# A change to a kernel

A Trainium2 kernel in raw Bass. Each change is traced through the code before it is run; then its result is given, and at the end why.

## The inputs

From the reference program:

~~~python
D_MODEL = 1024
BATCH = 1
SEQ = 1024
DEPTH = 1
DEC_BATCH = 8
DEC_SEQ = 8
PAST_LEN = 1024
PAGE_SIZE = 128
HG_HEADS = 4
HG_DK = 128
HG_DV = 128
HG_KW = HG_HEADS * HG_DK
HG_WIDTH = HG_HEADS * HG_DV
HG_CHUNK = 32
FOX_HEADS = 8
FOX_DH = 64
FOX_WIDTH = FOX_HEADS * FOX_DH
Q_BLOCK = 128
D_FF = 4 * D_MODEL
N_BRANCH = 2
N_MOD = 6
RMS_EPS = 1e-6
SPLIT_SIZES = (HG_KW, HG_KW, HG_WIDTH, HG_WIDTH, FOX_WIDTH, FOX_WIDTH, FOX_WIDTH, FOX_HEADS, N_BRANCH * D_MODEL)
IN_COLS = sum(SPLIT_SIZES)
SPLIT_IDX = [int(i) for i in np.cumsum(SPLIT_SIZES)[:-1]]
kernel_name = "hybrid_hgrn2_fox_adaln_step"
_drawn_inputs = setup_inputs
def setup_inputs(seed: int = 0) -> dict:
    key = jax.random.key(seed)
    ks = jax.random.split(key, 32)
    f32 = jnp.float32
    def nrm(k, shape, scale):
        return jax.random.normal(k, shape, f32) * scale
    n_pages = PAST_LEN // PAGE_SIZE
    n_used = DEC_BATCH * n_pages
    n_phys = n_used + max(1, n_used // 4)
    page_table = jax.random.permutation(ks[0], n_phys)[:n_used].reshape(DEC_BATCH, n_pages).astype(jnp.int32)
    return {
        'x_prompt': nrm(ks[1], (BATCH, SEQ, D_MODEL), 1.0),
        'x_sample': nrm(ks[2], (DEC_BATCH, DEC_SEQ, D_MODEL), 1.0),
        'c_prompt': nrm(ks[3], (BATCH, D_MODEL), 1.0),
        'c_sample': nrm(ks[4], (DEC_BATCH, D_MODEL), 1.0),
        'cache_k': nrm(ks[5], (DEPTH, n_phys, PAGE_SIZE, FOX_HEADS, FOX_DH), 1.0),
        'cache_v': nrm(ks[6], (DEPTH, n_phys, PAGE_SIZE, FOX_HEADS, FOX_DH), 1.0),
        'cache_logf': jax.nn.log_sigmoid(2.0 + nrm(ks[7], (DEPTH, n_phys, PAGE_SIZE, FOX_HEADS), 1.0)),
        'state_hgrn': nrm(ks[8], (DEPTH, DEC_BATCH, HG_HEADS, HG_DK, HG_DV), 0.5),
        'page_table': page_table,
        'ada_w': nrm(ks[9], (DEPTH, D_MODEL, N_MOD * D_MODEL), 0.5 * D_MODEL ** -0.5),
        'ada_b': nrm(ks[10], (DEPTH, N_MOD * D_MODEL), 0.02),
        'norm_mix_pre': 1.0 + nrm(ks[11], (DEPTH, D_MODEL), 0.02),
        'norm_mix_post': 1.0 + nrm(ks[12], (DEPTH, D_MODEL), 0.02),
        'norm_mlp_pre': 1.0 + nrm(ks[13], (DEPTH, D_MODEL), 0.02),
        'norm_mlp_post': 1.0 + nrm(ks[14], (DEPTH, D_MODEL), 0.02),
        'w_in': nrm(ks[15], (DEPTH, D_MODEL, IN_COLS), D_MODEL ** -0.5),
        'hgrn_lower_bounds': nrm(ks[16], (DEPTH + 1, HG_KW), 0.1),
        'hgrn_onorm': 1.0 + nrm(ks[17], (DEPTH, HG_DV), 0.02),
        'fox_b_f': 2.0 + nrm(ks[18], (DEPTH, FOX_HEADS), 0.1),
        'w_br_h': nrm(ks[19], (DEPTH, HG_WIDTH, D_MODEL), HG_WIDTH ** -0.5),
        'w_br_f': nrm(ks[20], (DEPTH, FOX_WIDTH, D_MODEL), FOX_WIDTH ** -0.5),
        'w_out': nrm(ks[21], (DEPTH, D_MODEL, D_MODEL), D_MODEL ** -0.5),
        'w_mlp_up': nrm(ks[22], (DEPTH, D_MODEL, D_FF), D_MODEL ** -0.5),
        'w_mlp_down': nrm(ks[23], (DEPTH, D_FF, D_MODEL), D_FF ** -0.5),
    }
def setup_inputs(seed=0):
    import zlib
    import numpy as np
    out = dict(_drawn_inputs(seed))
    spreads = {}
    factors = {'norm_mix_pre': 2.936,
     'norm_mix_post': 62.491,
     'norm_mlp_pre': 80.337,
     'norm_mlp_post': 113.319,
     'hgrn_onorm': 23.368,
     'cache_v': 2.953,
     'cache_logf': 64.0,
     'cache_k': 3.017}
    for name, (base, spread) in spreads.items():
        noise = np.random.default_rng([zlib.crc32(name.encode()), seed]).standard_normal(out[name].shape)
        drawn = base * np.exp(spread * noise) if base else spread * noise
        out[name] = __import__('jax').numpy.asarray(drawn.astype(out[name].dtype))
    for name, factor in factors.items():
        out[name] = (out[name] * factor).astype(out[name].dtype)
    return out
~~~

## The kernel

This version passes the check below. Parts that the changes do not touch are left out, as marked.

~~~python
from contextlib import ExitStack
import concourse.bass as bass
from concourse import mybir
F32 = mybir.dt.float32
F32R = mybir.dt.float32r
BF16 = mybir.dt.bfloat16
I32 = mybir.dt.int32
ALU = mybir.AluOpType
ACT = mybir.ActivationFunctionType
AX = mybir.AxisListType.X
P = 128
NEG = -1e30
EPS = 1e-6
HG_CHUNK = 32
def build_layer(nc, x_prompt, x_sample, c_prompt, c_sample, cache_k, cache_v, cache_logf, state_hgrn, page_table,
# ... lines 16 to 20 left out
    NB, LS, _ = x_sample.shape
    TS = NB * LS
    T = L + TS
    KD = D // P
    NT = L // P
# ... lines 26 to 38 left out
    HS = TS // 4
    NHB = FF // (8 * P)
# ... lines 41 to 72 left out
    with ExitStack() as ctx:
# ... lines 74 to 86 left out
        with nc.sbuf_tensor("x_cols", [P, KD, T], F32) as x_cols:
# ... lines 88 to 90 left out
        with nc.sbuf_tensor("key_room", [P, 8, 512], F32) as key_room:
# ... lines 92 to 116 left out
        stat = sb("stat", [P, NT + 1])
# ... lines 118 to 124 left out
        with nc.sbuf_tensor("mix", [P, G + HH, T], F32) as mix:
# ... lines 126 to 128 left out
        with nc.sbuf_tensor("work_r", [P, WORK], F32R) as work_r:
            pass
        work = sb("work", [P, WORK])
        def cut_r(at, n, rows=P):
# ... lines 133 to 145 left out
        psum = ctx.enter_context(nc.psum_tensor("psum", [P, 8 * 512], F32))
        def bank(i, a=0, b=512, rows=P):
# ... lines 148 to 160 left out
        x_landed = [sem(f"x_landed{i}") for i in range(NT // 2)]
# ... lines 162 to 193 left out
        y_ready, y_sq, y_rstd, x1_ready, x1_sq, x1_rstd, rows_calc, rows_tr, rows_stored, rows_landed = map(
            sem, ("y_ready", "y_sq", "y_rstd", "x1_ready", "x1_sq", "x1_rstd", "rows_calc", "rows_tr", "rows_stored",
                  "rows_landed"))
        x_stored = [sem(f"x_stored{i}") for i in range(3)]
        h2_scaled, h2_raw, h2_hi, pool_zeroed, hg_prep = map(
            sem, ("h2_scaled", "h2_raw", "h2_hi", "pool_zeroed", "hg_prep"))
        fin_scaled, fin_stored, fin_sample, fin_eps, merged_split = map(
            sem, ("fin_scaled", "fin_stored", "fin_sample", "fin_eps", "merged_split"))
        mw_landed = [sem(f"mw_landed{i}") for i in range(2)]
        mw_summed, mw_hi, mw_lo, prod_done, act_cp, fin_first, dve_read, y_added = map(
            sem, ("mw_summed", "mw_hi", "mw_lo", "prod_done", "act_cp", "fin_first", "dve_read", "y_added"))
# ... lines 205 to 210 left out
        def phase_end(eng, me, k, wait=True):
# ... lines 212 to 363 left out
        def tokens_of(v, s):
# ... lines 365 to 369 left out
            return v.rearrange(spread, c=H)[..., H - HS:H]
# ... lines 371 to 375 left out
        def merged_home(d):
            return merged_new[0].rearrange("p (j c) -> p j c", c=2 * P) if d == KD - 2 else \
                token_spread(x_cols[:, d, :])[:, :, 0:2 * P]
# ... lines 379 to 402 left out
        NQ = 16 * NHB
        NF = 5
# ... lines 405 to 417 left out
        assert len(JOBS) == NQ
        def up_count(g, b, p):
            return 16 * g + 4 * b + p
        STEPS = [4 if kind == "U" else 7 for kind, g, b, p in JOBS]
        FIRST = [sum(STEPS[0:q]) for q in range(NQ + 1)]
        PRODUCTS = [(q, i) for q in range(NQ) for i in range(STEPS[q])]
        DOWN_NO = [sum(kind == "D" for kind, g, b, p in JOBS[0:q]) for q in range(NQ + 1)]
        EVICTED = [(q, i) for q in range(NQ) for i in range(4 if JOBS[q][0] == "U" else 7)]
        FIRST_BANK = FIRST
        def block_end(e):
            return FIRST[JOBS.index(("D", e // 16, e // 4 % 4, 3)) + 1]
        def finished_in(q):
            if q and JOBS[q - 1][0] == "U" and q - 1 != LAST_UP and JOBS[q][0] == "U":
                return JOBS[q - 1]
            if q > 4 and JOBS[q - 1][0] == "D" and JOBS[q][0] == "U":
                return JOBS[q - 5]
            return None
        LAST_UP = max(q for q in range(NQ) if JOBS[q][0] == "U")
        def act_evictions(q):
            return 4 * (q - DOWN_NO[q]) + DOWN_NO[q]
        def job_bank(m):
            return bank((4, 5, 2, 3, 0, 1)[m % 6], 0, H)
        def weight_of(n):
            q, i = PRODUCTS[n]
            raw = mw_raw[q % 2]
            if JOBS[q][0] == "U":
                return raw[:, i // 2, 4 * (i % 2):4 * (i % 2) + 4, :]
            return (raw[:, 0, 0:4, :], w_sum[0], w_sum[1], raw[:, 0, 4:8, :], w_sum[2], w_sum[3], raw[:, 1, 4:8, :])[i]
        A_DONE = JOBS.index(("D", 0, NHB - 1, 3)) + 1
        FIN_AT = [FIRST[A_DONE] + 2 * f for f in range(NF)]
        LAST_BANKS = [(4, 5, 2, 3, 0, 1)[(FIRST[NQ] - 1 - back) % 6] for back in range(6)]
        LATE = sorted((0, 2, 4), key=lambda at: -min(LAST_BANKS.index(at), LAST_BANKS.index(at + 1)))
        FIN_BANK = [[6, 6, 6, 6, 6], [6, LATE[0], LATE[1], LATE[2], 6]]
        fin_tok = [[words(at, 1024, rows=P if f < 4 else 2 * HS)
                    for f, at in enumerate((U_AT[2], 23680, 23680 + 4 * H, 26632, 51688))],
                   [words(U_AT[0] + 1024 * f, 1024, rows=P if f < 4 else 2 * HS) for f in range(NF)]]
# ... lines 454 to 459 stand in the diff
        def fin_rows(f):
            return P if f < 4 else 2 * HS
        def fin_psum(g, f):
            at = 512 * FIN_BANK[g][f]
            return psum[0:fin_rows(f), at:at + 1024]
        def pt_column(e, kb):
            low = (e // 2 + 1) // 2
            return 2048 + P * kb if kb < low else 2560 + P * (kb - low)
        def score_span(a, gg):
            n = P * (a // 2 + 1)
            if a < 2 and gg == 1:
                return 1536 + 512 * a, n
            return 1024 * (a % 2) + (0 if n <= 512 else 512 - n // 2), n
        def by_batch(ap):
            return ap.rearrange("p (b l) -> p b l", l=LS)
        def per_batch(v, d):
            return v[:, d, 1:NC].unsqueeze(2).broadcast_to([P, NB, LS])
        block = ctx.enter_context(nc.Block())
        @block.sync
        def _(sp):
            sp.dma_start(c_rows[0:KD, :], c_prompt[0].rearrange("(k p) -> k p", p=P)).then_inc(c_landed, 16)
            sp.dma_start(c_rows[KD:NC * KD, :], c_sample.rearrange("b (k p) -> (b k) p", p=P)).then_inc(c_landed, 16)
            for t in range(0, NT, 2):
                sp.dma_start(xall[:, t, :], xp_v[:, t, :]).then_inc(x_landed[t // 2], 16)
# ... lines 484 to 544 left out
            def load_x(s):
                src = xs_v if ORDER[s] == NT else xp_v[:, ORDER[s], :]
                sp.dma_start(x_tok[s % 3][0:token_rows(s), :], src).then_inc(x_landed[s % 3], 16)
# ... lines 548 to 558 left out
            for d in range(KD - 2):
                if d >= 3:
                    sp.wait_ge(x_landed[d % 3], 32 + 16)
                sp.dma_start(merged_home(d), merged_dram[d].rearrange("p (j c) -> p j c", c=2 * P))\
                    .then_inc(x_landed[d % 3], 16)
# ... lines 564 to 571 left out
            for v in range(3):
                load_rows(v, rows_p[v], rows_s[v], rows_landed)
                load_out(5 + v)
            def load_weights(q):
                kind, g, b, p = JOBS[q]
                if q >= 2:
                    sp.wait_ge(mw_lo, FIRST[q - 1])
# ... lines 579 to 586 left out
            def load_post2(g):
                sp.dma_start(post2_p[g].rearrange("p (d x) -> p d x", x=P),
                             rows_of[0, 3].unsqueeze(0).broadcast_to([P, KD, P])).then_inc(rows_landed, 16)
                for i in range(NB // 2):
                    sp.dma_start(post2_s[g][LS * i:LS * i + LS, :].rearrange("p (d x) -> p d x", x=P),
                                 rows_of[1 + 4 * g + i, 3].unsqueeze(0).broadcast_to([LS, KD, P]))\
                        .then_inc(rows_landed, 16)
            sp.wait_ge(w_lo_ready, U_OUT + KD)
            load_weights(0)
            for s in range(NT + 1):
                r = token_rows(s)
                if s == NT:
                    sp.wait_ge(y_ready, NT + 1)
                    load_weights(1)
                sp.wait_ge(x1_ready, s + 1)
                sp.dma_start(yp_v[:, ORDER[s], :] if r == P else ys_v, x_tok[s % 3][0:r, :]).then_inc(x_stored[s % 3], 16)
                if s + 3 < NT + 1:
                    sp.wait_ge(x_stored[s % 3], 16 * (s // 3 + 1))
                    sp.wait_ge(h2_scaled, s + 1)
                    load_x(s + 3)
            for q in range(2, NQ):
                load_weights(q)
                if q == A_DONE + 1:
                    sp.wait_ge(rows_stored, 64 + 32)
                    sp.wait_ge(prod_done, FIRST[A_DONE])
                    load_post2(0)
            sp.wait_ge(mw_lo, FIRST[NQ - 1])
            load_post2(1)
            def rows_out(g, f):
                return yp_v[:, 4 * g + fin_tile_at(g, f), :] if f < 4 else ys_v[2 * HS * g:2 * HS * (g + 1), :]
            for i in range(3):
# ... lines 618 to 627 stand in the diff
            pool.drain()
            pool.affine_select(out=ident[:, :], in_=ident[:, :], compare_op=ALU.not_equal, fill=1.0, base=0,
                               pattern=[[-1, P]], channel_multiplier=1)
            pool.drain().then_inc(consts, 1)
            pool.memset(causal_neg[:, :], 0.0)
            pool.memset(ones[:, :], 1.0)
            pool.memset(tile_mask[:, :], 1.0)
            pool.memset(chunk_mask_s[:, :], 1.0)
            pool.memset(batch_mask[:, :], 1.0)
            pool.memset(new_neg_room[:, :], NEG)
            pool.memset(not_after[:, :, :], 1.0)
            pool.memset(pick_cols[:, :], 0.0)
            pool.memset(neg_pick_s[:, :], 0.0)
            pool.memset(half[:, :], -0.5)
            pool.drain()
            pool.affine_select(out=causal_neg[:, :], in_=causal_neg[:, :], compare_op=ALU.is_ge, fill=NEG, base=0,
                               pattern=[[-1, P]], channel_multiplier=1)
            def keep(ap, base, pattern, mul, fill):
                pool.affine_select(out=ap, in_=ap, compare_op=ALU.is_ge, fill=fill, base=base, pattern=pattern,
                                   channel_multiplier=mul)
            def chunks_only(ap, n, c):
                v = ap.rearrange("p (a b) -> p a b", b=c)
                keep(ap, 0, [[1, n]], -1, 0.0)
                pool.drain()
# ... lines 652 to 672 left out
            for first, last, step in ((0, 4, 2), (4, NT + 1, 5)):
                pool.wait_ge(x_norm, step)
                nc.gpsimd.tensor_tensor(stat[:, first:last], stat[:, first:last], half[:, first:last], ALU.pow)\
# ... lines 676 to 741 left out
            with pool.Fori(0, HH) as h:
# ... lines 743 to 748 left out
                for c in (1, 0):
                    nc.gpsimd.tensor_tensor(to_end[:, :, c:c + 1], to_end[:, :, c + 1:c + 2], decay_of(c + 1), ALU.mult)
                    pool.drain()
                nc.gpsimd.tensor_tensor(tile_decay.unsqueeze(2), to_end[:, :, 0:1], decay_of(0), ALU.mult)
# ... lines 753 to 788 left out
            def rstd(cell, done):
                nc.gpsimd.tensor_scalar(cell, cell, EPS, None, ALU.add)
                pool.drain()
                nc.gpsimd.tensor_tensor(cell, cell, half[0:cell.shape[0], 0:1], ALU.pow).then_inc(done, 1)
            def y_scale(s):
                pool.wait_ge(y_sq, s + 1)
                rstd(stat[0:token_rows(s), s:s + 1], y_rstd)
# ... lines 796 to 802 left out
                                     (rows_p if r == P else rows_s)[2][0:r, :])
                pool.drain().then_inc(h2_raw, 1)
            pool.wait_ge(rows_landed, 16 * 3 * (NB + 1))
            for s in range(4):
                y_scale(s)
            for s in range(3):
                x1_scale(s)
            for s in range(3):
                add_shift(s)
            y_scale(4)
            for s in range(3, NT + 1):
                x1_scale(s)
                if s < NT:
                    add_shift(s)
                if s != 4 and s + (2 if s == 3 else 1) <= NT:
                    y_scale(s + (2 if s == 3 else 1))
            def sample_columns(g):
                pool.wait_ge(y_added, 4 * NHB * (g + 1) + g)
                for (upper, half), cell in CELL.items():
                    pool.tensor_copy(y_samples[:, 4 * upper:4 * upper + 4, half, :], yT[:, :, cell, H - HS:H])
                pool.drain().then_inc(fin_sample, 1)
            def fin_scale(g, f):
                pool.wait_ge(y_sq, NT + 1 + NF * g + f + 1)
                cell = stat[0:fin_rows(f), f:f + 1]
                nc.gpsimd.tensor_scalar(cell, cell, EPS, None, ALU.add).then_inc(fin_eps, 1)
                pool.wait_ge(fin_eps, NF * g + f + 1)
                nc.gpsimd.tensor_tensor(cell, cell, half[0:fin_rows(f), 0:1], ALU.pow).then_inc(y_rstd, 1)
            def fin_store(g, f):
                pool.wait_ge(fin_scaled, NF * g + f + 1)
                dst = yp_v[:, 4 * g + fin_tile_at(g, f), :] if f < 4 else ys_v[2 * HS * g:2 * HS * (g + 1), :]
                pool.dma_start(dst, fin_tok[g][f], accum_op=ALU.add)\
                    .then_inc(fin_first if g == 0 and f == 0 else fin_stored, 16)
            for i in range(3):
                pool.wait_ge(x_stored[i], 16 * (NT + 1) // 3)
            sample_columns(0)
            for f in range(NF):
                fin_scale(0, f)
                fin_store(0, f)
            sample_columns(1)
            fin_scale(1, 0)
            fin_scale(1, 1)
# ... lines 844 to 850 stand in the diff
            def hi(base, per, it, j):
                n, slot, landed = number(base, per, it, j)
                split_hi(act, n, slot, landed)
            for t in range(1, NT, 2):
                act.dma_start(xall[:, t, :], xp_v[:, t, :]).then_inc(x_landed[t // 2], 16)
            act.dma_start(xs_tile, xs_v).then_inc(xs_landed, 16)
            def rows(at, n, src):
                act.dma_start(vec_rows[at:at + n, :], src).then_inc(vecs_landed, 16)
            rows(V_AB, NM, ada_b[0].rearrange("(k p) -> k p", p=P))
            rows(V_N1, KD, norm_mix_pre[0].rearrange("(k p) -> k p", p=P))
            rows(V_P1, KD, norm_mix_post[0].rearrange("(k p) -> k p", p=P))
            rows(V_N2, KD, norm_mlp_pre[0].rearrange("(k p) -> k p", p=P))
            rows(V_P2, KD, norm_mlp_post[0].rearrange("(k p) -> k p", p=P))
            rows(V_ON, 1, hgrn_onorm)
            rows(V_L0, 2 * HH, hgrn_lower_bounds[0:2].rearrange("r (h p) -> (r h) p", p=P))
            act.dma_start(fox_b[:, :], fox_b_f.rearrange("a h -> h a")).then_inc(vecs_landed, 16)
            act.sem_inc(w_hi_ready, 1)
            act.wait_ge(dve_consts_ready, 1)
            act.wait_ge(vecs_tr, 1)
            ACTIVATE(c_act[:, :], bank(7, 0, NC * KD), ACT.Silu)
            ACTIVATE(c_pad[:, :, 0:NC], bank(7, 0, NC * KD).rearrange("p (c k) -> p k c", k=KD), ACT.Silu)
            act.drain().then_inc(c_ready, 1)
            for t in (0, 1, 2, 4, 6):
                if t % 2 == 0:
                    act.wait_ge(x_landed[t // 2], 32)
                ACTIVATE(junk, xall[:, t, :], ACT.Square, accum_out=stat[:, t:t + 1])
# ... lines 877 to 881 left out
            ACTIVATE(junk[0:TS, :], xs_tile, ACT.Square, accum_out=stat[0:TS, NT:NT + 1])
            act.wait_ge(x_norm, 3)
            act.drain().then_inc(x_norm, 1)
            for t in range(NT):
# ... lines 886 to 889 left out
                ACTIVATE(x_cols[:, :, P * t:P * t + P], psum[:, 1024 + 1024 * (t % 2):2048 + 1024 * (t % 2)]
# ... lines 891 to 896 left out
            for d in range(KD):
                ACTIVATE(h_hi[:, d, 0:L], x_cols[:, d, 0:L], ACT.Identity, scale=pre1[:, d, 0:1],
# ... lines 899 to 905 left out
            ACTIVATE(omlb[:, :], lb_diff[:, :], ACT.Sigmoid, scale=-1.0)
# ... lines 907 to 911 left out
            def log_forget():
                ACTIVATE(lf_a, lf_T, ACT.Abs, bias=fox_b[:, 0:1])
                act.drain()
                ACTIVATE(lf_a, lf_a, ACT.Exp, scale=-1.0)
# ... lines 916 to 923 left out
            def heads(it, first=False, last=False):
                for gg in range(2):
                    g = 2 * it + gg
                    for j, (dst, scale) in enumerate(((fkT, 1.0), (fqT, float(DH) ** -0.5), (fvT, 1.0))):
# ... lines 928 to 936 left out
                        ACTIVATE(dst, acc(slot), ACT.Copy, scale=scale)
                        for head in range(2):
# ... lines 939 to 942 left out
                            if j == 1:
                                for rows in (own, other):
                                    ACTIVATE(q_hi[head][rows, 0:L], acc(slot)[own, 0:L], ACT.Copy, scale=scale)
# ... lines 946 to 953 left out
                    for a in range(17):
                        if a and a % 2 == 0:
                            high_copy(a - 1)
                        if a < 16:
# ... lines 958 to 961 left out
                            ACTIVATE(probs[a % 2][:, 0:n], psum[:, at:at + n], ACT.Exp,
                                     bias=nmax[:, a % 2:a % 2 + 1], accum_out=sums[:, a:a + 1])
# ... lines 964 to 982 left out
            def sample(b, last=False):
                act.wait_ge(smax_ready, b + 1)
                ACTIVATE(sP, psum[:, 0:PAST + TS], ACT.Exp, bias=nmax[:, 0:1], accum_out=sums[:, 0:1])
# ... lines 986 to 997 left out
            with act.Fori(0, HH) as h:
                act.wait_ge(unit_done, 4 * h + (U_HG + 1))
                a0 = acc(U_HG % 2)
                ACTIVATE(hK, a0, ACT.Sigmoid, scale=-1.0)
# ... lines 1002 to 1005 left out
                ACTIVATE(hQ, acc((U_HG + 1) % 2), ACT.Copy, scale=float(DK) ** -0.5).then_inc(acc_read, 1)
# ... lines 1007 to 1011 left out
                ACTIVATE(hN, hB, ACT.Exp, scale=-1.0)
# ... lines 1013 to 1018 left out
                for t in range(NT + 1):
# ... lines 1020 to 1025 left out
                    ACTIVATE(hF[0:r, P * (t % 2):P * (t % 2) + P], h_otok[0:r, t, :],
                             ACT.Square, accum_out=h_ms[0:r, t:t + 1])
# ... lines 1028 to 1030 left out
            def merged_high(e):
# ... lines 1032 to 1034 left out
                if d < KD - 2:
                    act.wait_ge(x_landed[d % 3], 32 + 16 * (d // 3 + 1))
# ... lines 1037 to 1100 left out
            def token_squares(s, src, ready, cell, done):
                act.wait_ge(ready, s + 1)
                ACTIVATE(sq_out[0:token_rows(s), :], src, ACT.Square, scale=1.0 / 32.0, accum_out=cell)
                act.drain().then_inc(done, 1)
            def y_squares(s):
                r = token_rows(s)
                token_squares(s, psum[0:r, y_out(s):y_out(s) + 1024], y_ready, stat[0:r, s:s + 1], y_sq)
            def x1_squares(s):
                r = token_rows(s)
                token_squares(s, x_tok[s % 3][0:r, :], x1_ready, stat2[0:r, s:s + 1], x1_sq)
            def high_part(s):
                act.wait_ge(h_tr, NT + s + 1)
                src = h2_cols(s)
                if ORDER[s] == NT:
                    src = src.rearrange("p k (j c) -> p k j c", c=HS)
                ACTIVATE(tokens_of(h_hi, s), src, ACT.Copy).then_inc(h2_hi, 1)
            def weight_high(n):
# ... lines 1118 to 1122 left out
                if n >= RING:
                    act.wait_ge(prod_done, n - RING + 1)
# ... lines 1125 to 1154 left out
            def up_high(job, top):
                _, g, b, p = job
                e = up_count(g, b, p)
                if e >= 4:
                    act.wait_ge(prod_done, block_end(e - 4))
                if e >= 16 and b == 0 and p == 2:
                    act.wait_ge(fin_first, 16)
                if e >= 16 and b == 0 and p == 3:
                    act.wait_ge(fin_scaled, NF)
                if e == 1:
                    for i in range(3):
                        act.wait_ge(x_stored[i], 16 * (NT + 1) // 3)
# ... lines 1167 to 1169 left out
                    ACTIVATE(ut_h[p], u_new[:, 4:8, :], ACT.Copy).then_inc(u_high, 1)
                else:
                    act.wait_ge(u_squared, 2 * e + 2)
                    ACTIVATE(ub_h[p], u_new[:, 1:4, :], ACT.Copy).then_inc(u_high, 1)
            def copy_out(q):
                d = DOWN_NO[q]
                act.wait_ge(prod_done, FIRST[q] + 1)
                if d >= 2:
                    act.wait_ge(y_added, d - 1)
                if d == 16:
                    act.wait_ge(fin_stored, 16 * (NF - 1))
                ACTIVATE(job_copy[d % 2][:, C11, :], job_bank(FIRST_BANK[q]), ACT.Copy).then_inc(act_cp, 1)
            def relu_out(q, tile):
                _, g, b, p = JOBS[q]
                act.wait_ge(prod_done, FIRST[q] + 2 * tile + 2)
                act.wait_ge(u_split, 2 * up_count(g, b, p))
                for half in range(2):
                    ACTIVATE(u_new[:, CELL[tile, half], :], job_bank(FIRST_BANK[q] + 2 * tile + half), ACT.Relu)\
                        .then_inc(act_cp, 1)
            def square(job, tile):
                _, g, b, p = job
                act.wait_ge(u_squared, 2 * up_count(g, b, p) + tile)
                act.drain()
                cells = u_new[:, 2 * tile:2 * tile + 2, :]
                ACTIVATE(cells, cells, ACT.Square).then_inc(u_squared, 1)
            def fin_squares(g, f):
                act.wait_ge(y_ready, NT + 1 + NF * g + f + 1)
                r = fin_rows(f)
                ACTIVATE(fin_tok[g][f], fin_psum(g, f), ACT.Square, scale=1.0 / 32.0, accum_out=stat[0:r, f:f + 1])
                act.drain().then_inc(y_sq, 1)
            for n, (q, i) in enumerate(PRODUCTS):
                up, p = JOBS[q][0] == "U", JOBS[q][3]
                if not up and i == 0:
                    copy_out(q)
                if i == 0 and finished_in(q):
                    up_high(finished_in(q), False)
                    up_high(finished_in(q), True)
                if n - 1 in FIN_AT:
                    fin_squares(0, FIN_AT.index(n - 1))
                if up and i % 2 == 1:
                    relu_out(q, i // 2)
                    if JOBS[q + 1][0] == "U" or q == LAST_UP:
                        square(JOBS[q], i // 2)
                if not up and p == 0 and q - 1 != LAST_UP and i in (1, 2):
                    square(JOBS[q - 1], i - 1)
                if n + RING < len(PRODUCTS):
                    weight_high(n + RING)
                if q == LAST_UP and i == 3:
                    up_high(JOBS[q], False)
                    up_high(JOBS[q], True)
                if n == 1:
                    high_part(8)
                if n == 9:
                    act.wait_ge(rows_tr, 2)
                    ACTIVATE(post2_T, bank(7, 0, P, rows=KD * NC), ACT.Copy)
                    act.drain()
                    act.dma_start(rows_dram[:, 3, :], post2_T).then_inc(rows_stored, 16)
            for f in range(NF):
                fin_squares(1, f)
        @block.vector
        def _(dve):
# ... lines 1231 to 1234 left out
            v.memset(stat[:, :], 1.0)
# ... lines 1236 to 1239 left out
            def square_of(t):
                dve.wait_ge(x_landed[t // 2], 32)
                v.tensor_tensor(squares, xall[:, t, :], xall[:, t, :], ALU.mult)
                dve.drain()
                v.tensor_reduce(stat[:, t:t + 1], squares, axis=AX, op=ALU.add)
                dve.drain()
            def mean(first, last):
                v.tensor_scalar(stat[:, first:last], stat[:, first:last], 1.0 / D, EPS, ALU.mult, ALU.add)\
# ... lines 1248 to 1253 left out
            for t in range(NT):
# ... lines 1255 to 1259 left out
                v.tensor_scalar(xall[:, t, :], xall[:, t, :], stat[:, t:t + 1], None, ALU.mult).then_inc(x_scaled, 1)
            v.tensor_scalar(xs_tile, xs_tile, stat[0:TS, NT:NT + 1], None, ALU.mult).then_inc(x_scaled, 1)
            dve.wait_ge(vecs_copied, 1)
            v.tensor_sub(lb_diff[:, :], vec[:, V_L0:V_L0 + HH], vec[:, V_L1:V_L1 + HH])
            v.tensor_scalar(new_neg_own, bank(6, P, P + LS).unsqueeze(1).broadcast_to([P, NB, LS]), -NEG, NEG,
                            ALU.mult, ALU.add)
            dve.wait_ge(mod_step, 2)
            v.tensor_tensor(mod[:, 0:NM1, :].rearrange("p (c m) i -> p c m i", m=4),
                            bank(2).rearrange("p (m c x) -> p c m x", c=4, x=32)[:, :, :, 0:NC],
                            vec[:, V_AB:V_AB + NM1].rearrange("p (c m) -> p c m", m=4).unsqueeze(3)
                            .broadcast_to([P, 4, 4, NC]), ALU.add)
            dve.drain()
            def times_norm(dst, row, weight, plus_one):
                w = vec[:, weight:weight + KD].unsqueeze(2).broadcast_to([P, KD, NC])
                v.scalar_tensor_tensor(dst[:, :, :], mod[:, row * KD:row * KD + KD, :], 1.0 if plus_one else 0.0, w,
                                       ALU.add, ALU.mult)
# ... lines 1276 to 1279 left out
            v.tensor_tensor(hs_tmp, bank(1).rearrange("p (d b l) -> p d b l", b=NB, l=LS),
                            pre1[:, :, 1:NC].unsqueeze(3).broadcast_to([P, KD, NB, LS]), ALU.mult)
            dve.drain()
            v.tensor_tensor(hs_tmp, hs_tmp, mod[:, 0:KD, 1:NC].unsqueeze(3).broadcast_to([P, KD, NB, LS]), ALU.add)
            dve.drain().then_inc(hs_step, 1)
            flat = junk[:, 0:KD * TS].rearrange("p (d t) -> p d t", t=TS)
            def h_tile(d):
                if d >= 3:
                    dve.wait_ge(ff_used, d - 2)
                v.tensor_scalar(h_f32[d % 3][:, 0:L], x_cols[:, d, 0:L], pre1[:, d, 0:1], mod[:, d, 0:1], ALU.mult,
                                ALU.add)
# ... lines 1291 to 1303 left out
            def log_forget():
                dve.wait_ge(lf_ln, 1)
                dve.wait_ge(pool_zeroed, 1)
                v.tensor_scalar(lf_m, lf_T, fox_b[:, 0:1], 0.0, ALU.add, ALU.min)
# ... lines 1308 to 1310 left out
                v.tensor_tensor_scan(lf_d, scan_ones[0:FH, :], lf_T[:, 0:L], 0.0, ALU.mult, ALU.add)
# ... lines 1312 to 1388 left out
            v.tensor_tensor_scan(d_past[:, 0:PAST], scan_ones, psum[0:TS, 1536:1536 + PAST], 0.0, ALU.mult,
                                 ALU.add)
            dve.drain()
            dve.wait_ge(lf_new_moved, 16 * NB)
            v.tensor_tensor_scan(d_past[:, PAST:PAST + LS], scan_ones[:, 0:LS], d_past[:, PAST:PAST + LS],
                                 d_past[:, PAST - 1:PAST], ALU.mult, ALU.add)
# ... lines 1395 to 1399 left out
            def queries(b):
                for i in range(2):
                    v.tensor_copy(sQ[64 * i:64 * i + 64, :, LS * i:LS * i + LS],
                                  q_new[64 * i:64 * i + 64, :, bass.ds(b * LS, LS)])
                    v.tensor_scalar(pick[64 * i:64 * i + 64, :], neg_pick_s[:, :], batch_mask[:, bass.ds(b, 1)], None,
                                    ALU.mult)
# ... lines 1406 to 1424 left out
            def sample(b, first=False, last=False, before_last=False):
# ... lines 1426 to 1441 left out
                v.tensor_scalar(sO, bank(7, 0, P), rinv[:, 0:1], None, ALU.mult).then_inc(so_copied, 1)
# ... lines 1443 to 1457 left out
            def head(h, last=False):
                dve.wait_ge(acc_read, 4 * h + (U_HG + 1))
                om, lbh = omlb[:, bass.ds(h, 1)], lb[:, bass.ds(h, 1)]
                v.tensor_tensor(hK, hK, om.broadcast_to([P, T]), ALU.mult)
                v.tensor_tensor(hF, hF, om.broadcast_to([P, T]), ALU.mult)
                dve.drain()
                v.tensor_tensor(hF, hF, lbh.broadcast_to([P, T]), ALU.add).then_inc(fb_ready, 1)
                lo(U_HG, 4, h, 2)
                dve.wait_ge(eb_ready, 2 * h + 1)
                v.tensor_tensor_scan(hB, reset[:, :], hF, 0.0, ALU.mult, ALU.add).then_inc(fb_ready, 1)
# ... lines 1468 to 1473 left out
                v.tensor_tensor(hK[:, 0:L].rearrange("p (n c) -> p n c", c=HG_CHUNK),
                                hN[:, 0:L].rearrange("p (n c) -> p n c", c=HG_CHUNK),
                                chunk_ends(hE[:, 0:L], HG_CHUNK), ALU.mult)
                v.tensor_tensor(by_batch(hK[:, L:T]), by_batch(hN[:, L:T]), chunk_ends(hE[:, L:T], LS), ALU.mult)
# ... lines 1478 to 1481 left out
                v.tensor_tensor(kE.rearrange("p (t c x) -> p t c x", c=CP, x=HG_CHUNK),
                                hK[:, 0:L].rearrange("p (t c x) -> p t c x", c=CP, x=HG_CHUNK),
                                to_end.unsqueeze(3).broadcast_to([P, NT, CP, HG_CHUNK]), ALU.mult)
                dve.drain().then_inc(hg_ops, 1)
                v.tensor_tensor(q_from1[:, :, HG_CHUNK:2 * HG_CHUNK], in_tiles(hQ[:, 0:L], 3, 4),
                                decay_of(2).broadcast_to([P, NT, HG_CHUNK]), ALU.mult)
                dve.drain()
                dve.wait_ge(hg_prep, 2 * h + 2)
                v.tensor_tensor(q_from0[:, :, HG_CHUNK:3 * HG_CHUNK], q_from1,
                                decay_of(1).broadcast_to([P, NT, 2 * HG_CHUNK]), ALU.mult)
                dve.drain()
                v.tensor_tensor(in_tiles(qS, 1, 4), q_from0, decay_of(0).broadcast_to([P, NT, 3 * HG_CHUNK]), ALU.mult)
# ... lines 1494 to 1505 left out
                v.tensor_tensor(kd_by_b, h_kdtok[0:TS, NT, :].unsqueeze(1).broadcast_to([TS, NB, DK]),
                                batch_mask[:, :].unsqueeze(2).broadcast_to([TS, NB, DK]), ALU.mult)
                dve.drain().then_inc(masked_ready, 1)
                for t in range(NT):
# ... lines 1510 to 1518 left out
                    v.scalar_tensor_tensor(states[(t + 1) % 4], states[t % 4], tile_decay[:, t:t + 1],
                                           bank(6 + t % 2, 0, P), ALU.mult, ALU.add).then_inc(s_ready, 1)
# ... lines 1521 to 1527 left out
                for b in range(NB):
                    end = L + LS * (b + 1) - 1
                    v.scalar_tensor_tensor(s_states[:, b, :], s_states[:, b, :], hE[:, end:end + 1],
                                           psum[:, P * b:P * b + P], ALU.mult, ALU.add)
                dve.drain().then_inc(s_new_ready, 1)
                dve.wait_ge(hss_ready, h + 1)
                v.tensor_scalar(h_ms, h_ms, 1.0 / DV, EPS, ALU.mult, ALU.add).then_inc(hms_ready, 1)
                dve.wait_ge(hrstd, h + 1)
                v.tensor_tensor(h_otok[:, 0:NT, :], h_otok[:, 0:NT, :],
                                h_ms[:, 0:NT].unsqueeze(2).broadcast_to([P, NT, DV]), ALU.mult)
                v.tensor_scalar(h_otok[0:TS, NT, :], h_otok[0:TS, NT, :], h_ms[0:TS, NT:NT + 1], None, ALU.mult)
# ... lines 1539 to 1541 left out
                for i, (a, b, src) in enumerate(((L, T, bank(2, 0, TS)), (0, L, psum[:, 3072:3072 + L]))):
                    dve.wait_ge(ho_tr, 2 * h + i + 1)
                    v.scalar_tensor_tensor(mixed_head[:, a:b], src, vec[:, V_ON:V_ON + 1], hS[:, a:b], ALU.mult,
                                           ALU.mult).then_inc(ho_mixed, 1)
# ... lines 1546 to 1561 left out
            def merge_pair(it, first=False, last=False):
                for dd in range(2):
# ... lines 1564 to 1599 left out
                    v.tensor_tensor(mod[:, bass.ds(at, 4), :], bank(7, 0, P).rearrange("p (m x) -> p m x", x=32)[:, :, 0:NC],
                                    vec[:, bass.ds(at, 4)].unsqueeze(2).broadcast_to([P, 4, NC]), ALU.add)\
# ... lines 1602 to 1625 left out
            def y_normed(s):
                r = token_rows(s)
                dve.wait_ge(y_rstd, s + 1)
                if s >= 3:
                    dve.wait_ge(h_tr, NT + s - 2)
                v.scalar_tensor_tensor(y_tok[s % 3][0:r, :], psum[0:r, y_out(s):y_out(s) + 1024], stat[0:r, s:s + 1],
                                       rows_for(s)[0][0:r, :], ALU.mult, ALU.mult).then_inc(acc_read, 1)
                dve.drain()
            def add_x(s):
                r = token_rows(s)
                dve.wait_ge(x_landed[s % 3], 16 * (s // 3 + 5))
                v.tensor_add(x_tok[s % 3][0:r, :], x_tok[s % 3][0:r, :], y_tok[s % 3][0:r, :])
                dve.drain().then_inc(x1_ready, 1)
            def x1_normed(s):
                r = token_rows(s)
                dve.wait_ge(x1_rstd, s + 1)
                v.scalar_tensor_tensor(y_tok[s % 3][0:r, :], x_tok[s % 3][0:r, :], stat2[0:r, s:s + 1],
                                       rows_for(s)[1][0:r, :], ALU.mult, ALU.mult)
                dve.drain().then_inc(h2_scaled, 1)
            def low_part(s):
                dve.wait_ge(h2_hi, s + 1)
                src = h2_cols(s)
                if ORDER[s] == NT:
                    src = src.rearrange("p k (j c) -> p k j c", c=HS)
                v.tensor_sub(tokens_of(h_lo, s), src, tokens_of(h_hi, s).bitcast(F32)).then_inc(h_split, 1)
            def weight_sum(q, j):
                raw = mw_raw[q % 2]
                dve.wait_ge(mw_landed[q % 2], 32 * (q // 2 + 1))
                if DOWN_NO[q]:
                    before = max(r for r in range(q) if JOBS[r][0] == "D")
                    dve.wait_ge(mw_lo, FIRST[before] + (1, 2, 4, 5)[j] + 1)
                if DOWN_NO[q] == 16 and j == 0:
                    dve.wait_ge(fin_stored, 16 * (NF - 1))
                if j in (1, 3):
                    dve.wait_ge(mw_summed, 4 * DOWN_NO[q] + j // 2 + 1)
                a, b, op = ((raw[:, 1, 0:4, :], raw[:, 1, 4:8, :], ALU.add), (w_sum[0], raw[:, 0, 0:4, :], ALU.subtract),
# ... lines 1662 to 1667 left out
            dve.wait_ge(rows_landed, 16 * 3 * (NB + 1))
# ... lines 1669 to 1719 left out
            def output(q, i):
                kind, g, b, p = JOBS[q]
                d = DOWN_NO[q]
                n, cells, u2 = FIRST[q], job_copy[d % 2], job_u2[d % 2]
                out = yT[:, p, :, :] if b == 0 else cells
                dve.wait_ge(prod_done, n + i + 1)
                if i == 2:
                    dve.wait_ge(act_cp, act_evictions(q) + 1)
                    if b == 0 and p == 0:
                        if g:
                            dve.wait_ge(y_ready, NT + 1 + NF)
# ... lines 1731 to 1737 left out
                if i == 4:
                    v.tensor_add(cells[:, C21, :], u2, job_bank(n + 4)).then_inc(dve_read, 1)
                    if q == NQ - 1:
# ... lines 1741 to 1744 left out
                    if q == NQ - 1:
                        dve.wait_ge(dve_read, 8 * d + 5)
                        v.tensor_add(yT[:, p, C22, :], yT[:, p, C22, :], cells[:, C22, :])
                if i == 5:
                    dve.wait_ge(dve_read, 8 * d + 3)
                    v.tensor_add(out[:, C12, :], cells[:, C12, :], job_bank(n + 5)).then_inc(dve_read, 1)
                    if q == NQ - 1:
                        dve.wait_ge(dve_read, 8 * d + 6)
                        v.tensor_add(yT[:, p, C12, :], yT[:, p, C12, :], cells[:, C12, :]).then_inc(y_added, 1)
                if i == 6:
                    v.tensor_add(out[:, C21, :], cells[:, C21, :], job_bank(n + 6)).then_inc(dve_read, 1)
                    if q == NQ - 1:
# ... lines 1757 to 1764 left out
            def fin_tile(g, f):
                dve.wait_ge(rows_landed, 16 * (3 * (NB + 1) + (1 + NB // 2) * (g + 1)))
                dve.wait_ge(y_rstd, NT + 1 + NF * g + f + 1)
                r = fin_rows(f)
                v.scalar_tensor_tensor(fin_tok[g][f], fin_psum(g, f), stat[0:r, f:f + 1],
                                       (post2_p if f < 4 else post2_s)[g], ALU.mult, ALU.mult).then_inc(fin_scaled, 1)
            for n, (q, i) in enumerate(PRODUCTS):
                up, p = JOBS[q][0] == "U", JOBS[q][3]
                if i == 0 and finished_in(q):
                    if JOBS[q - 1][0] == "U":
                        for part in range(4):
                            combine(JOBS[q - 1], part)
                    up_low(finished_in(q), False)
                    up_low(finished_in(q), True)
                if not up and i >= 2:
                    output(q, i)
                if not up and p == 3 and q - 4 != LAST_UP and i in (1, 2, 3, 4):
                    combine(JOBS[q - 4], i - 1)
                at = (0, 1, 2, 3) if up else (0, 1, 3, 4)
                if i in at and q + 1 < NQ and JOBS[q + 1][0] == "D":
                    weight_sum(q + 1, at.index(i))
                if q == LAST_UP and i == 3:
                    for part in range(4):
                        combine(JOBS[q], part)
                if n - 1 in FIN_AT:
                    fin_tile(0, FIN_AT.index(n - 1))
                if n + RING < len(PRODUCTS):
                    weight_low(n + RING)
                if q == LAST_UP and i == 3:
                    up_low(JOBS[q], False)
                    up_low(JOBS[q], True)
                if n == 0:
                    x1_normed(8)
                    v.tensor_add(y_tok[2], y_tok[2], rows_p[2])
# ... lines 1799 to 1811 stand in the diff
            c_cols = c_act[:, :].rearrange("p (c k) -> p k c", k=KD)
            pe.wait_ge(consts, 1)
            pe.wait_ge(c_landed, 32)
            tr(bank(7, 0, NC * KD), c_rows[:, :], ident[0:NC * KD, 0:NC * KD]).then_inc(vecs_tr, 1)
            pe.wait_ge(c_ready, 1)
            def mod_tile(k):
                pe.wait_ge(ada_landed[k % 6], 16 * (k // 6) + 16)
                for c in range(4):
                    last = mm(bank(0)[32 * c:32 * c + 32, :], c_pad[:, k, :], ada_ring[k % 6][:, 512 * c:512 * c + 512],
                              start=(k == 0), stop=(k == KD - 1))
                last.then_inc(ada_used, 1)
            def x_tile(t):
                pe.wait_ge(x_scaled, t + 1)
                if t >= 2:
                    pe.wait_ge(h_copied, t - 1)
                for d in range(KD):
                    last = tr(psum[:, 1024 + 1024 * (t % 2) + P * d:1024 + 1024 * (t % 2) + P * d + P],
                              xall[:, t, P * d:P * d + P], ident[:, :])
                last.then_inc(h_tr, 1)
            x_tile(0)
            x_tile(1)
            mod_tile(0)
            x_tile(2)
            x_tile(3)
            mod_tile(1)
# ... lines 1837 to 2217 left out
            for k in range(KD):
# ... lines 2219 to 2221 left out
                for s in range(4):
# ... lines 2223 to 2227 left out
                    if k == KD - 1:
                        last.then_inc(y_ready, 1)
# ... lines 2230 to 2235 left out
            for s in range(4, NT + 1):
                pe.wait_ge(acc_read, U_OUT + (s - 3 if s < 6 else s - 1))
                for k in range(KD):
                    last = out_step(s, k)
                    if k == KD - 1:
                        last.then_inc(y_ready, 1)
# ... lines 2242 to 2257 left out
            def up_product(n):
# ... lines 2259 to 2273 left out
                last.then_inc(prod_done, 1)
# ... lines 2275 to 2279 left out
                    for w, m in ((ring_hi, high), (ring_hi, low), (ring_lo, high)):
                        done = mm(job_bank(FIRST_BANK[q] + i), w[n % RING][:, k, :], m[k][:, at, :],
                                  start=(k == 0 and w is ring_hi and m is high), stop=(k == 3 and w is ring_lo))
                return done
            def down_product(n):
                q, i = PRODUCTS[n]
                _, g, b, p = JOBS[q]
                early = RING if q == LAST_UP + 1 else 0
                for j in range(early if i == 0 else 0):
                    pe.wait_ge(mw_lo, n + j + 1)
                    bank_free(FIRST_BANK[q] + j)
                    down_steps(n + j, 0, 3)
                if i >= early:
                    pe.wait_ge(mw_lo, n + 1)
                    bank_free(FIRST_BANK[q] + i)
                if p == 0 and i < 2:
                    pe.wait_ge(u_split, 2 * up_count(g, b, 4) - 1 + i)
                down_steps(n, 3 if i < early else 0, 4).then_inc(prod_done, 1)
            def fin_transposed(g, f):
                at, t = 512 * FIN_BANK[g][f], fin_tile_at(g, f)
                if f == 0:
                    pe.wait_ge(y_added, 4 * NHB * (g + 1))
                if g == 1 and f == 2:
                    pe.wait_ge(y_added, 4 * NHB * 2 + 1)
                if g == 0 and f > 0:
                    pe.wait_ge(fin_scaled, f)
                if g == 1 and f == 4:
                    pe.wait_ge(fin_scaled, NF + 1)
                if f == 4:
                    pe.wait_ge(fin_sample, g + 1)
                for c in range(KD):
                    src = y_samples[:, c, :, :].rearrange("p h c -> p (h c)") if f == 4 else \
                        yT[:, c % 4, CELL[c // 4, t // 2], P * (t % 2):P * (t % 2) + P]
                    last = tr(psum[0:fin_rows(f), at + P * c:at + P * c + P], src, ident[:, :])
                last.then_inc(y_ready, 1)
            pe.wait_ge(h_split, KD + 7)
            for n, (q, i) in enumerate(PRODUCTS):
                if n in (2, 4):
                    pe.wait_ge(acc_read, U_OUT + 7 + n // 2)
                if JOBS[q][0] == "U":
                    if JOBS[q][1:] == (1, 0, 0):
                        pe.wait_ge(h_split, KD + NT + 1)
                    up_product(n)
                else:
                    down_product(n)
                if n == 0:
                    h2_transposed(7)
                if n == 4:
                    h2_transposed(8)
                if n == 8:
                    pe.wait_ge(h_split, KD + NT + 1)
                    pe.wait_ge(rows_calc, 2)
                    tr(bank(7, 0, P, rows=KD * NC), post2[:, :, :].rearrange("p d i -> p (d i)"), ident[:, :])\
                        .then_inc(rows_tr, 1)
                if n in FIN_AT:
                    fin_transposed(0, FIN_AT.index(n))
            for f in range(NF):
# ... lines 2337 to 2360 left out
~~~

## The check

Each version is built for the chip and then run in the instruction-level simulator with its race detector on. The run must end, and the outputs must be finite and agree with the reference within bounds. A version can fail by a data race, a semaphore race, a deadlock, NaN or inf, wrong values, a read of memory that it has not written, or a refusal by the build. The simulator fills memory that was never written with NaN and refuses most reads of bytes that still belong to an earlier tile.

## Change 1, to the kernel above

~~~diff
--- before.py
+++ after.py
@@ -454,6 +454,7 @@
         post2_p = [words(U_AT[3], 1024), words(17408, 1024)]
         post2_s = [words(U_AT[3] + 1024, 1024, rows=2 * HS), words(18432, 1024, rows=2 * HS)]
         x1_last = words(27752, 1024)
+        x1_samples = x_cols[0:2 * HS, 0, 0:1024]
         y_samples = words(52712, KD, 2, HS)
         def fin_tile_at(g, f):
             return f if g == 0 else (2, 3, 0, 1, 4)[f]
@@ -618,10 +619,14 @@
                 sp.wait_ge(x_stored[i], 16 * (NT + 1) // 3)
             sp.wait_ge(mw_lo, FIRST[NQ])
             sp.dma_start(x1_last, rows_out(1, 3)).then_inc(x_landed[3], 16)
-            sp.wait_ge(x1_ready, NT + 2)
-            sp.dma_start(rows_out(1, 3), fin_tok[1][3]).then_inc(x_stored[0], 16)
-            sp.wait_ge(x_stored[0], 16 * (NT + 1) // 3 + 16)
-            sp.wait_ge(fin_stored, 16 * (2 * NF - 2))
+            sp.wait_ge(prod_done, FIRST[NQ - 1])
+            sp.dma_start(x1_samples, rows_out(1, 4)).then_inc(x_landed[2], 16)
+            for i in range(2):
+                sp.wait_ge(x1_ready, NT + 2 + i)
+                sp.dma_start(rows_out(1, 3 + i), fin_tok[1][3 + i]).then_inc(x_stored[i], 16)
+            for i in range(2):
+                sp.wait_ge(x_stored[i], 16 * (NT + 1) // 3 + 16)
+            sp.wait_ge(fin_stored, 16 * (2 * NF - 3))
         @block.gpsimd
         def _(pool):
             pool.memset(ident[:, :], 0.0)
@@ -844,7 +849,6 @@
             for f in range(2, NF):
                 fin_scale(1, f)
                 fin_store(1, f - 2)
-            fin_store(1, NF - 1)
         @block.scalar
         def _(act):
             copy, ACTIVATE = nc.scalar.copy, nc.scalar.activation
@@ -1799,13 +1803,19 @@
                     dve.drain().then_inc(h2_raw, 1)
                 if n == 1:
                     low_part(8)
-            for f in range(NF):
+            def last_tile(f, rows):
+                r = fin_rows(f)
+                dve.wait_ge(y_sq, NT + 1 + NF + f + 1)
+                v.tensor_mul(fin_tok[1][f], fin_psum(1, f), (post2_p if f < 4 else post2_s)[1])
+                dve.drain()
+                dve.wait_ge(y_rstd, NT + 1 + NF + f + 1)
+                v.scalar_tensor_tensor(fin_tok[1][f], fin_tok[1][f], stat[0:r, f:f + 1], rows, ALU.mult, ALU.add)                    .then_inc(x1_ready, 1)
+            for f in range(3):
                 fin_tile(1, f)
-                if f == 3:
-                    dve.wait_ge(fin_scaled, NF + f + 1)
-                    dve.wait_ge(x_landed[3], 32 + 16)
-                    v.tensor_add(fin_tok[1][f], fin_tok[1][f], x1_last)
-                    dve.drain().then_inc(x1_ready, 1)
+            dve.wait_ge(x_landed[3], 32 + 16)
+            last_tile(3, x1_last)
+            dve.wait_ge(x_landed[2], 16 * 8)
+            last_tile(4, x1_samples)
         @block.tensor
         def _(pe):
             mm, tr = nc.tensor.matmul, nc.tensor.transpose
~~~

### Trace

1. The diff, hunk by hunk.
 - Hunk 1 adds the name `x1_samples = x_cols[0:2 * HS, 0, 0:1024]`: 32 partitions, 1024 fp32 words.
 - Hunk 2 (sync queue) adds a wait on `prod_done`, a load of `rows_out(1, 4)` raising `x_landed[2]`, and two stores raising `x_stored[0]` and `x_stored[1]`. The final `fin_stored` wait becomes `16 * (2 * NF - 3)`.
 - Hunk 3 removes `fin_store(1, NF - 1)` from the Pool queue.
 - Hunk 4 (Vector) keeps `fin_tile(1, f)` for f = 0..2. `last_tile` handles f = 3 and 4, using `y_sq`, `y_rstd`, `x_landed[2]`, `x_landed[3]`, `x1_ready`, `fin_tok[1]` and `fin_psum(1, f)`.

2. Sizes. NT = 8, KD = 8, TS = 64, HS = 16, T = 1088, NF = 5. `fin_rows(4)` is 32. `rows_out(1, 4)` is `ys_v[32:64, :]`, so [32, 1024]. `x1_samples` is [32, 1024], within the 1088 words of `x_cols[:, 0, :]`. `fin_tok[1][4]`, `post2_s[1]` and `fin_psum(1, 4)` are also 32 rows of 1024. All shapes agree.

3. Does `x_landed[2]` reach exactly 128? The opening loads of tiles 4 (sync) and 5 (ScalarE queue) give 32. The merged loads for d = 2 and 5 give 64. `load_x` for s = 2, 5, 8 gives 112, matching `16 * (s // 3 + 5)` = 112 at s = 8. The new load gives 128 = `16 * 8`. The DMA page of the Trainium skill warns that two DMAs in flight on one semaphore can fill each other's counts. Here the s = 8 load landed before `x1_ready` reached 9, and sync waited for that and for all `x_stored` counts before the new load. The wait can be met only by the new load together with finished ones.

4. `x_landed[3]`: tiles 6 and 7 give 32 and `x1_last` adds 16, so 48 = `32 + 16`. The `x1_last` load is unchanged.

5. `x1_ready` stands at 9 after the nine `add_x` calls. `last_tile(3, ...)` makes it 10 and `last_tile(4, ...)` makes it 11. Sync waits for `NT + 2 + i` = 10, then 11. The increment sits on the producing `scalar_tensor_tensor`, so it fires on completion, and the DMA that follows reads finished data.

6. `x_stored`: the nine row stores give 48 on each semaphore. The new stores make `x_stored[0]` and `x_stored[1]` 64. The final waits ask for `16 * 9 // 3 + 16` = 64. Waits for 48 by Pool, ScalarE and sync come before the new stores in the dependency chain, and an extra increment cannot satisfy them early.

7. `fin_stored`: g = 0, f = 0 goes to `fin_first`, and f = 1..4 give 64. For g = 1 the Pool loop `for f in range(2, NF)` stores f - 2 = 0, 1, 2, giving 112. The new wait is 16 * 7 = 112. The removed store was the eighth. No output store is left unwaited: tiles 0..2 use this count, and tiles 3 and 4 use `x_stored`.

8. `fin_scaled` now ends at 8 rather than 10. Does a waiter need more? `fin_store(1, 2)` needs 8. `fin_transposed(1, 4)` needs `NF + 1` = 6. `up_high` needs 5. The former Vector wait for `NF + f + 1` at f = 3 is removed with its block. No printed wait exceeds 8. The tail of the TensorE stream, after `for f in range(NF):`, is left out.

9. Is there a cycle? Pool runs `fin_scale(1,0)`, `(1,1)`, `(1,2)`, store 0, `(1,3)`, store 1, `(1,4)`, store 2. `fin_scale(1, 4)` needs `y_sq` for f = 4, which needs `fin_transposed(1, 4)`, which needs `fin_scaled` 6 from `fin_tile(1, 0)` and `fin_sample` 2 from Pool, which is earlier. Vector `fin_tile(1, 2)` needs `y_rstd` for f = 2 only. `last_tile(3)` needs `y_rstd` 9 + 5 + 4 = 18, which Pool raises before store 1, and store 1 needs only `fin_tile(1, 1)`. Sync waits for `prod_done` at `FIRST[NQ - 1]`, before the last job, and TensorE does not wait for the sync queue's tail. The chain runs forward.

10. The new early read of PSUM: `v.tensor_mul(fin_tok[1][f], fin_psum(1, f), ...)` waits for `y_sq` at 14 + f + 1. `fin_squares(1, f)` issues `act.drain().then_inc(y_sq, 1)` after its ACTIVATE, which itself waited for `y_ready`. So the transposes are done, ScalarE has finished reading that PSUM, and its square output into `fin_tok[1][f]` has landed. Could a bank conflict arise? For f = 3 Vector reads the pair at `LATE[2]` while ScalarE may square f = 4 in banks 6 and 7; `LATE` holds only 0, 2 and 4. For f = 4 nothing printed follows on banks 6 and 7. That closes both the write-after-write and the bank question.

11. The in-place second instruction reads what `tensor_mul` wrote. The Vector page warns that the automatic flush does not protect a same-engine read after write. Here an explicit `dve.drain()` stands between them, followed by a wait on `y_rstd`. The statistic `stat[0:r, f:f + 1]` is written by Pool with `.then_inc(y_rstd, 1)`, and the wait count 14 + f + 1 selects that cell. Input and output use identical element positions, so the overlap is exact.

12. Operand legality: `tensor_mul` has one PSUM and one SBUF tensor. The `scalar_tensor_tensor` has two SBUF tensors and a pointer scalar, all starting at partition 0, so its inputs share a quadrant. `post2_p[1]` and `post2_s[1]` are guarded by the `rows_landed` wait in `fin_tile(1, 0)`, earlier on the same queue, whose count for g = 1 covers all the loads.

13. DRAM ordering. `rows_out(1, 4)` is `ys_v[32:64]`. It is written by the x1 store, confirmed by the `x_stored` waits on sync before the load. The accumulate of `fin_store(0, 4)` covers `ys_v[0:32]`, disjoint. With `fin_store(1, 4)` gone, only the new plain store writes those rows again, and it follows `x1_ready` 11, hence the landed load. Tile f = 3 goes to `yp_v` tile 5, which no accumulate covers.

14. Values: formerly x1 + psum * rstd * post2 by an accumulating DMA. Now (psum * post2) * rstd + x1 on Vector. Only the rounding order differs.

15. The bytes of `x1_samples`. `x_cols` comes from a `with` that closes, so its room can be allocated again; lines 88 to 90, which may name the later tenant, are left out. The printed uses under that name are the columns of x and `merged_home(d)`, both before the MLP. Any tenant read by up products is finished, because `LAST_UP` precedes job `NQ - 1` and sync waits for `prod_done` at `FIRST[NQ - 1]`. Sync has also waited for `mw_lo` at `FIRST[NQ]`, so weight splitting is over. A tenant still live in the last job, such as `yT` or the job copies, would be damaged, but no printed line puts one there. `y_samples`, `x1_last` and `fin_tok` come from `words(...)` instead. The question stays partly open.

16. Weighing. Every semaphore count closes exactly, the removed store is matched in the final wait, and the new Vector reads are ordered by `y_sq`, `y_rstd`, the drain and the landing counts. The riskiest access is the load into `x1_samples`; `sp.wait_ge(prod_done, FIRST[NQ - 1])` and the `mw_lo` wait before it each order it after the old tenants. If it fails, a race on that room is likeliest. The forecast is a pass.

Verdict before the run: it passes the check (chance of passing: 82 in 100).

### Result

The version passed the check. It also gave the right result on a Trainium2 chip.

## Why change 1 passed

A near version failed with a data race:

~~~text
PsumBankConflict: PSUM bank conflict (core 0): Activation READ(psum) and the earlier DVE READ(psum) both use PSUM bank 6, partitions 0-31, and nothing orders them: the earlier instruction is DVE instruction #1714 and engine Activation is only synchronized with DVE instructions through #1711.
Prior Instruction I-10699 : DVE TensorTensor wait:S[y_ready]>=15 out=[dt.float32@region3_set:[[16576, 128], [1, 1024]]] in=[dt.float32@psum_set+3072:[[4096, 128], [1, 1024]], dt.float32@region0_set:[[6144, 128], [1, 1024]]] op=AluOpType.mult 
[cut]
~~~

From that version to this one (the hunks that bear on the fault; 3 others are left out):

~~~diff
--- before.py
+++ after.py
@@ -1201,5 +1200,5 @@
                 act.wait_ge(y_ready, NT + 1 + NF * g + f + 1)
                 r = fin_rows(f)
-                ACTIVATE(last_squares[0:r, :] if g else fin_tok[g][f], fin_psum(g, f), ACT.Square, scale=1.0 / 32.0, accum_out=stat[0:r, f:f + 1])
+                ACTIVATE(fin_tok[g][f], fin_psum(g, f), ACT.Square, scale=1.0 / 32.0, accum_out=stat[0:r, f:f + 1])
                 act.drain().then_inc(y_sq, 1)
             for n, (q, i) in enumerate(PRODUCTS):
@@ -1805,30 +1804,17 @@
                 if n == 1:
                     low_part(8)
-            def last_weighted(f):
-                dve.wait_ge(y_ready, NT + 1 + NF + f + 1)
-                return v.tensor_mul(fin_tok[1][f], fin_psum(1, f), (post2_p if f < 4 else post2_s)[1])
-            def last_scaled(f):
+            def last_tile(f, rows):
+                r = fin_rows(f)
+                dve.wait_ge(y_sq, NT + 1 + NF + f + 1)
+                v.tensor_mul(fin_tok[1][f], fin_psum(1, f), (post2_p if f < 4 else post2_s)[1])
+                dve.drain()
                 dve.wait_ge(y_rstd, NT + 1 + NF + f + 1)
-                v.tensor_scalar(fin_tok[1][f], fin_tok[1][f], stat[:, f:f + 1], None, ALU.mult).then_inc(fin_scaled, 1)
-            def last_added(f, rows):
-                dve.wait_ge(y_rstd, NT + 1 + NF + f + 1)
-                v.scalar_tensor_tensor(fin_tok[1][f], fin_tok[1][f], stat[0:fin_rows(f), f:f + 1], rows, ALU.mult,
-                                       ALU.add).then_inc(x1_ready, 1)
-            dve.wait_ge(rows_landed, 16 * (3 * (NB + 1) + (1 + NB // 2) * 2))
-            last_weighted(0)
-            dve.drain().then_inc(fin_scaled, 1)
-            last_weighted(1)
-            dve.drain()
-            last_scaled(0)
-            last_weighted(3)
-            dve.drain()
-            last_scaled(1)
-            fin_tile(1, 2)
+                v.scalar_tensor_tensor(fin_tok[1][f], fin_tok[1][f], stat[0:r, f:f + 1], rows, ALU.mult, ALU.add)                    .then_inc(x1_ready, 1)
+            for f in range(3):
+                fin_tile(1, f)
             dve.wait_ge(x_landed[3], 32 + 16)
-            last_added(3, x1_last)
-            last_weighted(4)
-            dve.drain()
+            last_tile(3, x1_last)
             dve.wait_ge(x_landed[2], 16 * 8)
-            last_added(4, x1_samples)
+            last_tile(4, x1_samples)
         @block.tensor
         def _(pe):
~~~

The easiest place to break was the Vector read of PSUM, which now comes before the `y_rstd` wait. `v.tensor_mul(fin_tok[1][f], fin_psum(1, f), ...)` reads banks that ScalarE reads in `fin_squares(1, f)`, which also writes `fin_tok[1][f]`. `dve.wait_ge(y_sq, NT + 1 + NF + f + 1)` holds it: ScalarE raises `y_sq` on `act.drain()` after that ACTIVATE. The waits are 18 for f = 3 and 19 for f = 4.

The near version shows what that line prevents. Its `last_weighted(f)` waited only for `y_ready`. The message's `wait:S[y_ready]>=15` is 8 + 1 + 5 + 0 + 1, so f = 0, and `psum_set+3072` is bank 6. The Vector read and a ScalarE read, likely the ACTIVATE of `fin_squares(1, 0)`, followed the same transposes with nothing between them. Sending the squares to `last_squares` removed the clash over `fin_tok`, not the one over the bank.

The rule comes from the message and the Trainium skill's PSUM page: two engines on one bank and quadrant at the same time collide, reads against reads included. By that page the near version could collide on a chip, if the two reads overlap in time (not run).

In this version tiles 0 to 2 use `fin_tile`, which waits for `y_rstd` and so for the finished squares. In `last_tile`, for tiles 3 and 4, `dve.drain()` separates the two Vector instructions.

The trace in hindsight. Step 10 decided it: the `y_sq` wait closes both the write to `fin_tok[1][f]` and the shared bank; the bank is where the near version failed, at tile 0. Step 14 is false for tile 3: the old code added `x1_last` on Vector with `v.tensor_add` and stored the tile with a plain DMA, and of the two tiles only tile 4 went through the accumulating DMA; its conclusion about rounding stands. Recounted: `x_landed[2]` 32 + 32 + 48 + 16 = 128; `x_stored` 48 + 16 = 64; `fin_stored` 64 + 48 = 112; `fin_scaled` 5 + 3 = 8; `y_rstd` for f = 3 is 18.

Step 16 ranks `x1_samples` as the riskiest access; the near run shows the bank read as the place that broke. Step 15 rested on left-out lines about later tenants of the `x_cols` room, and step 8 left the end of the TensorE stream unseen. The simulator pass settles both doubts for the checker, and the chip gave the right result.

To carry over. When an engine gains a read of a PSUM bank and quadrant that another engine also reads, check that the wait of one of the two covers the other engine's finished read, not only the producer's write; a separate output buffer does not order the bank.
